# A change to a kernel

A Trainium2 kernel in raw Bass. Each change is traced through the code before it is run; then its result is given, and at the end why.

## The inputs

From the reference program:

~~~python
D_MODEL = 1024
BATCH = 1
SEQ = 256
DEPTH = 1
SSD_HEADS = 16
SSD_HEAD_DIM = 64
SSD_INNER = SSD_HEADS * SSD_HEAD_DIM
SSD_GROUPS = 2
SSD_STATE = 128
SSD_CONV = 4
SSD_CHUNK = 128
CONV_CH = SSD_INNER + 2 * SSD_GROUPS * SSD_STATE
SB_HEADS = 8
SB_HEAD_DIM = 64
SB_INNER = SB_HEADS * SB_HEAD_DIM
SB_BLOCK = 128
N_BRANCH = 2
MEM_LEN = 256
XA_HEADS = 4
XA_HEAD_DIM = 128
XA_INNER = XA_HEADS * XA_HEAD_DIM
N_EXPERTS = 32
TOP_K = 4
D_FF = D_MODEL
SWIGLU_LIMIT = 7.0
SWIGLU_ALPHA = 1.702
MOE_BLOCK = 256
EPS = 1e-6
SPLIT_Z = SSD_INNER
SPLIT_XBC = SPLIT_Z + CONV_CH
SPLIT_DT = SPLIT_XBC + SSD_HEADS
SPLIT_Q = SPLIT_DT + SB_INNER
SPLIT_K = SPLIT_Q + SB_INNER
SPLIT_V = SPLIT_K + SB_INNER
N_IN = SPLIT_V + N_BRANCH * D_MODEL
kernel_name = "hybrid_ssd_stickbreak_moe_block"
~~~

The reference program's inputs, by name, type and shape:

~~~text
x: float32 [1, 256, 1024]
mem: float32 [1, 256, 1024]
g_mix: float32 [1, 1024]
w_in: float32 [1, 1024, 6160]
conv_w: float32 [1, 4, 1536]
conv_b: float32 [1, 1536]
dt_bias: float32 [1, 16]
a_log: float32 [1, 16]
d_skip: float32 [1, 16]
g_ssd: float32 [1, 1024]
w_ssd_out: float32 [1, 1024, 1024]
w_sb_out: float32 [1, 512, 1024]
w_out: float32 [1, 1024, 1024]
g_xattn: float32 [1, 1024]
g_mem: float32 [1, 1024]
w_xq: float32 [1, 1024, 512]
w_xkv: float32 [1, 1024, 1024]
w_xo: float32 [1, 512, 1024]
g_moe: float32 [1, 1024]
w_router: float32 [1, 1024, 32]
b_router: float32 [1, 32]
w_gu: float32 [1, 32, 1024, 2048]
b_gu: float32 [1, 32, 2048]
w_down: float32 [1, 32, 1024, 1024]
b_down: float32 [1, 32, 1024]
g_final: float32 [1024]
~~~

## The kernel

This version passes the check below. Parts that the changes do not touch are left out, as marked.

~~~python
from contextlib import ExitStack
import numpy as np
import concourse.bass as bass
from concourse import mybir
F32 = mybir.dt.float32
F32R = mybir.dt.float32r
BF16 = mybir.dt.bfloat16
U32 = mybir.dt.uint32
I32 = mybir.dt.int32
ALU = mybir.AluOpType
ACT = mybir.ActivationFunctionType
AX = mybir.AxisListType
P = 128
D = 1024
T = 256
TB = T // P
KD = D // P
EPS = 1e-6
H_SSD, PD, NST, GRP = 16, 64, 128, 2
CONV = 4
NCB = (D + 2 * GRP * NST) // P
# ... lines 22 to 24 left out
NE, TOPK, FF = 32, 4, 1024
# ... lines 26 to 34 left out
SW = 512
SLOTS = 64
GE = 4
BODY = 8
NIT = NE // BODY
NPASS = T // SLOTS
# ... lines 41 to 44 left out
GU_PR = KD // 2
EXP_PR = GU_PR + FF // P // 4
# ... lines 47 to 65 left out
CHUNKS = [(n, c) for n, st in enumerate(STRIPES) for c in range(st[3] // 4)]
# ... lines 67 to 69 left out
FRONT_CH = len(CHUNKS)
# ... lines 71 to 74 left out
    before = EMPTIED[:EMPTIED.index(n) + 1]
# ... lines 76 to 107 left out
STEP_PR = BODY * EXP_PR
assert (LAST_RAW % RING_SPLIT, RING_SPLIT, X_SLOT) == (2, 5, 5)
assert STEP_PR % OLD_PAIRS == 0
assert PAIRS == 2 * QUADS and halves_pair(FRONT_CH - 3) == 3 and halves_pair(FRONT_CH - 1) == 5
DN_PR = EXP_PR - GU_PR
MAIN_PR = NE * EXP_PR
def gu_at(n, c):
    return c if n == 0 else n * EXP_PR - DN_PR + c
def dn_at(n, c):
    return (n + 1) * EXP_PR - DN_PR + GU_PR + c if n < NE - 1 else MAIN_PR - DN_PR + c
ONCE = PAIRS
GATHERED_IN = {3: (0, 2, 4, 6), **{n: (2 * (n % GE),) for n in range(GE, NE - GE)}}
# ... lines 120 to 125 stand in the diff
LAST_WHOLE = MAIN_PR // 2 - 11
def home(m):
    return (m - (ONCE < m < SHIFTED)) % PAIRS
def whole(quad):
    return HALVED <= quad <= LAST_WHOLE
def pair_sem(m):
    return home(m) - home(m) % 2 if whole(m // 2) else home(m)
def pair_filled(m):
    if m == ONCE:
        return 16
    return 16 * sum(i != ONCE and pair_sem(i) == pair_sem(m) and not (whole(i // 2) and i % 2)
                    for i in range(m + 1 if not whole(m // 2) else m - m % 2 + 1))
def last_user(m):
    return max(i for i in range(m - m % 2 if whole(m // 2) else m)
# ... lines 140 to 145 stand in the diff
SQUARED = {"x": 1, "y": 5, "mem": 7, "h1": 8, "h2": 10, "final0": 11, "final1": 12}
# ... lines 147 to 153 stand in the diff
    mats = {"w_in": w_in[0], "w_xkv": w_xkv[0], "w_ssd_out": w_ssd_out[0], "w_sb_out": w_sb_out[0],
            "w_out": w_out[0], "w_xq": w_xq[0], "w_xo": w_xo[0]}
    ctx = ExitStack()
    with ctx:
        def sb(name, shape, dt=F32):
            return ctx.enter_context(nc.sbuf_tensor(name, shape, dt))
        def sem(name):
            return ctx.enter_context(nc.semaphore(name))
# ... lines 162 to 169 left out
        nT = sb("nT", [P, KD, T])
# ... lines 171 to 191 left out
        xn = sb("xn", [P, TB, D])
# ... lines 193 to 197 left out
        pcol = sb("pcol", [P, ROWS])
        ident = sb("ident", [P, P])
# ... lines 200 to 210 left out
        ss = sb("ss", [P, 16])
# ... lines 212 to 242 left out
        prow = xbuf[0:ROWS, 0:P]
# ... lines 244 to 260 left out
        hn2 = xn
# ... lines 262 to 268 left out
        bdn = xs[:, 0, 0:SW]
        gfin = xs[:, 1, :]
        xgT = [xs[:].rearrange("p b d -> p (b d)").rearrange("p (k s) -> p k s", k=KD),
               nT]
        gl = xbuf[:, 0:512]
        ul = xbuf[:, 512:1024]
        sg = xbuf[:, 1024:1536]
# ... lines 276 to 281 stand in the diff
        oh4 = scr[:, 2, 0:TB * TOPK * NE].rearrange("p (b j e) -> p b j e", b=TB, j=TOPK)
        ohg = xbuf[:, 2048:2048 + TB * TOPK * NE].rearrange("p (b j e) -> p b j e", b=TB, j=TOPK)
        hotT = scr[:, 3, 2 * P:4 * P].rearrange("p (b t) -> p b t", b=TB)
# ... lines 285 to 298 left out
            return once[:, :, :] if m == ONCE else pair_home(home(m))
        def main_full(m):
            return once_in if m == ONCE else pair_full[pair_sem(m)]
# ... lines 302 to 309 stand in the diff
        chunk_used = sem("chunk_used")
        consts = sem("consts")
        sq_done = sem("sq_done")
        rstd, mean_sq = sem("rstd"), sem("mean_sq")
# ... lines 314 to 320 stand in the diff
        pt_done, pcol_ready = sem("pt_done"), sem("pcol_ready")
        tap_out, conv_done, silu_done = sem("tap_out"), sem("conv_done"), sem("silu_done")
        stripe_out = {"act": sem("stripe_out_act"), "dve": sem("stripe_out_dve"), "conv": conv_done}
        dt_hi, dt_lo, dt_chan, dt_taken = map(sem, ("dt_hi", "dt_lo", "dt_chan", "dt_taken"))
        dt_proj, dt_raw, dt_exp, dt_log, a_ready, da_ready = map(
            sem, ("dt_proj", "dt_raw", "dt_exp", "dt_log", "a_ready", "da_ready"))
        cs_done, cs_exp, cb_done, cbm_ready = map(sem, ("cs_done", "cs_exp", "cb_done", "cbm_ready"))
        xs_tr, xs_out, xdt_ready = sem("xs_tr"), sem("xs_out"), sem("xdt_ready")
        d_ready, seg_done, e_ready, g_ready, ydiag = map(
            sem, ("d_ready", "seg_done", "e_ready", "g_ready", "ydiag"))
        y_taken = sem("y_taken")
# ... lines 332 to 339 stand in the diff
            sem, ("xq_half", "xq_out", "xa_trout_dve", "xo_half", "h2_added", "h2_act", "h2_dve", "wr_ready"))
        rt_done, rt_max, rt_exp, rt_mask, rk_done, rk_ready, gt_out = map(
            sem, ("rt_done", "rt_max", "rt_exp", "rt_mask", "rk_done", "rk_ready", "gt_out"))
        hot_ready, gathered, gather_out = sem("hot_ready"), sem("gathered"), sem("gather_out")
        gl_ready, gu_read, sg_ready, act_ready = map(
            sem, ("gl_ready", "gu_read", "sg_ready", "act_ready"))
        ht_done, ht_out, at_done, at_out, yb_ready, comb_done, y_done, yb_last, up_ready, \
            gatehot_made, sel_ready = map(
# ... lines 348 to 353 stand in the diff
        hn_hi_ready, hn_lo_ready = sem("hn_hi_ready"), sem("hn_lo_ready")
        block = ctx.enter_context(nc.Block())
        def low_part(eng, ops, name, m, tiles=range(KT)):
            eng.wait_ge(slot_full[slot(m)], filled(m))
            for k in tiles:
                eng.wait_ge(hi_ready, hi_count(m, k))
                c = slice(k * SW, (k + 1) * SW)
# ... lines 361 to 366 left out
        def _(sp_):
# ... lines 368 to 374 left out
            def fetch_down(w, e, c, full, tail=None):
                src = w_down[0, bass.ds(e, 1), :, :].rearrange("e (p k) n -> p (e k) n", p=P)[:, 4 * c:4 * c + 4, :]
                dst = w.rearrange("p a (k n) -> p (a k) n", k=2)
                if tail is None:
                    sp_.dma_start(dst, src).then_inc(full, 16)
                else:
                    sp_.dma_start(dst[:, 0:2, :], src[:, 0:2, :]).then_inc(full, 16)
                    sp_.dma_start(dst[:, 2:4, :], src[:, 2:4, :]).then_inc(tail, 16)
# ... lines 383 to 386 left out
            def first_free(q):
                r, late = QUAD_ORDER[q // 2], q % 2
                if r == 0:
                    eng, count = lo_count(LAST_RAW + 1 if late else FRONT_CH - 1)
                    sp_.wait_ge(lo_ready[eng], count)
                elif r == 1 and not late:
                    eng, count = lo_count(LAST_RAW + 2)
                    sp_.wait_ge(lo_ready[eng], count)
                    sp_.wait_ge(chunk_used, products_done(FIRST["xq"]))
                elif r == KV_QUAD and not late:
                    sp_.wait_ge(xa_lg, H_XA)
                    sp_.wait_ge(chunk_used, products_done(FIRST["xv"]))
                    sp_.wait_ge(xa_o, 2)
                elif r == KV_QUAD:
                    sp_.wait_ge(stripe_out["dve"], emptied(FIRST["sb_out"] + 2)[1])
                elif r != SPARE_QUAD:
                    sp_.wait_ge(chunk_used, next(m for m in range(FRONT_CH - SPLIT, FRONT_CH)
                                                 if 2 * r + late == halves_pair(m)) + 1)
            sp_.dma_start(h[:], x[0].rearrange("(b p) d -> p b d", p=P)).then_inc(x_in, 16)
            for row, vec, n in ((ROW_MIX, g_mix, KD), (ROW_XATTN, g_xattn, KD), (ROW_MEM, g_mem, KD),
                                (ROW_SSD, g_ssd, KD), (ROW_CB, conv_b, NCB)):
# ... lines 408 to 413 stand in the diff
                    for eng, count in lo_counts(m - RING_SPLIT).items():
                        sp_.wait_ge(lo_ready[eng], count)
                src = mats[mat][c * 4 * P:(c + 1) * 4 * P, col:col + SW]
                sp_.dma_start(ring_slot(m).rearrange("p (k n) -> p k n", k=4),
                              src.rearrange("(k p) n -> p k n", p=P)).then_inc(slot_full[slot(m)], 16)
                if m == RING_SPLIT - 1:
                    sp_.dma_start(w_dt[:], w_in[0, :, COL_DT:COL_Q].rearrange("(k p) n -> p k n", p=P)
                                  ).then_inc(dtw_in, 16)
                    for i, vec in enumerate((dt_bias, a_log, d_skip)):
                        sp_.dma_start(head_rows[:, i, :], vec[0].partition_broadcast(P)).then_inc(dtw_in, 16)
                if m == RING_SPLIT + 1:
                    sp_.dma_start(wr[:].rearrange("p (c k) n -> p c k n", k=4),
                                  w_router[0].rearrange("(c p k) n -> p c k n", p=P, k=4)).then_inc(late_in, 16)
                    sp_.dma_start(gmoe[:].rearrange("p (c k) -> p c k", k=4),
                                  g_moe[0].rearrange("(c p k) -> p c k", p=P, k=4)).then_inc(late_in, 16)
                    sp_.dma_start(brt[:], b_router[0].partition_broadcast(P)).then_inc(late_in, 16)
                if m == CHUNK_AT[(FIRST["gate"] + 3, 1)]:
                    sp_.wait_ge(ydiag, 8)
                    sp_.wait_ge(xw_ready, 1)
                    sp_.dma_start(memx[:], mem[0].rearrange("(b p) d -> p b d", p=P)).then_inc(mem_in, 16)
                if m == CHUNK_AT[(FIRST["xk"], 0)]:
                    fetch_down(main_pair(dn_at(0, 0)), 0, 0, main_full(dn_at(0, 0)))
                if m == CHUNK_AT[(FIRST["xk"], 1)]:
                    sp_.wait_ge(sb_o, 4)
                    for i in range(4):
                        sp_.dma_start(bgu[quadrant(i), :], b_gu[0, :, i * SW:(i + 1) * SW]).then_inc(moe_in, 16)
                if m == CHUNK_AT[(FIRST["xv"], 0)]:
                    sp_.wait_ge(chunk_used, products_done(FIRST["sb_out"] + 2))
# ... lines 442 to 445 left out
            def pair_free(m):
                if m < dn_at(0, 0):
                    first_free(home(m))
                elif m == ONCE:
                    sp_.wait_ge(seeded, TB)
                    sp_.wait_ge(tr_done, 4 * TR_H2 + 4)
                    sp_.wait_ge(rt_done, TB)
                else:
                    sp_.wait_ge(chunk_used, FRONT_CH + last_user(m) + 1)
# ... lines 455 to 458 left out
            for n in range(2, NE + 1):
                for c in range(GU_PR):
                    if n < NE:
                        m = gu_at(n, c)
                        if not whole(m // 2):
# ... lines 464 to 467 left out
                            fetch_quad(m, n, c)
                if n == NE - 3:
                    sp_.wait_ge(chunk_used, FRONT_CH + gu_at(NE - GE - 1, GU_PR))
# ... lines 471 to 477 stand in the diff
                        if not whole(m // 2):
                            pair_free(m)
                            fetch_down(main_pair(m), n - 1, c, main_full(m),
# ... lines 481 to 484 left out
            def overflow_pairs(it, g):
                for j in range(BODY):
                    for c in range(EXP_PR):
                        m = j * EXP_PR + c
                        sp_.wait_ge(chunk_used, it * STEP_PR + (FRONT_CH + MAIN_PR + m - OLD_PAIRS + 1))
# ... lines 490 to 493 left out
                            fetch_down(w, g * BODY + j, c - GU_PR, full)
            with sp_.If(overflow_cond(sp_)):
                sp_.wait_ge(chunk_used, FRONT_CH + MAIN_PR)
# ... lines 497 to 505 stand in the diff
            sp_.wait_ge(out_sem, 16 * TB)
        @block.gpsimd
        def _(pool):
            def root(name, c0, cols, width, dve_sums=0):
# ... lines 510 to 512 left out
                s = ss[:, c0:c0 + cols]
                nc.gpsimd.tensor_scalar(s, s, 1.0 / width, EPS, ALU.mult, ALU.add).then_inc(mean_sq, 1)
                roots[0] += 1
                pool.wait_ge(mean_sq, roots[0])
                nc.gpsimd.tensor_tensor(s, s, mhalf[:, 0:cols], ALU.pow).then_inc(rstd, 1)
            roots = [0]
            nc.gpsimd.memset(ident[:], 0.0).then_inc(consts, 1)
# ... lines 520 to 523 left out
            nc.gpsimd.affine_select(out=ident[:], in_=ident[:], compare_op=ALU.not_equal, fill=1.0, base=0,
                                    pattern=[[-1, P]], channel_multiplier=1).then_inc(consts, 1)
            for dst, src, pat, cm, op in ((u_incl, ones, 1, -1, ALU.is_ge), (u_strict, ones, 1, -1, ALU.is_gt),
# ... lines 527 to 537 left out
            pool.wait_ge(late_in, 48)
            nc.gpsimd.tensor_tensor(wr[:], wr[:], gmoe[:].unsqueeze(2).broadcast_to([P, KD, NE]),
                                    ALU.mult).then_inc(wr_ready, 1)
            pool.wait_ge(wr_ready, 1)
            for i in range(4):
# ... lines 543 to 545 left out
                nc.gpsimd.tensor_copy(identx[quadrant(i), 0:NPASS * NE].rearrange("p (a e) -> p a e", e=NE),
                                      one.unsqueeze(1).broadcast_to([NE, NPASS, NE])).then_inc(consts, 1)
                pool.wait_ge(consts, 5 + 4 + 2 + 2 * i + 1)
                nc.gpsimd.tensor_copy(identx[quadrant(i), NPASS * NE:], one[:, 0:TABW - NPASS * NE]).then_inc(consts, 1)
# ... lines 550 to 567 left out
        def _(pe):
            mm = nc.tensor.matmul
# ... lines 570 to 591 left out
            def channel_products(n, src, c, b0, tiles):
# ... lines 593 to 609 left out
                i.then_inc(chunk_used, 1)
            def first_products(c, b0, passes):
# ... lines 612 to 628 left out
                i.then_inc(chunk_used, 1)
# ... lines 630 to 643 left out
            def token_products(n, src, c, b0, tiles, blocks=range(TB)):
# ... lines 645 to 658 left out
                if b == TB - 1:
                    i.then_inc(chunk_used, 1)
                elif n == FIRST["xo"] + 1:
                    i.then_inc(xo_half, 1)
            def transposes(n, src):
                for half in range(2):
                    for b in range(TB):
                        if half == 0:
                            pe.wait_ge(normed, NORMED[n])
                        for k in range(4):
                            i = nc.tensor.transpose(ps[:, 4 + 2 * b + half, k * P:(k + 1) * P],
                                                    src[:, b, (4 * half + k) * P:(4 * half + k + 1) * P], ident[:])
                        i.then_inc(tr_done, 1)
            def pair_transposes(src, quarters):
                for j in quarters:
                    for k in (2 * j, 2 * j + 1):
                        for b in range(TB):
                            i = nc.tensor.transpose(ps[:, K_BANK[j], k % 2 * T + b * P:k % 2 * T + (b + 1) * P],
                                                    src[:, b, k * P:(k + 1) * P], ident[:])
                    i.then_inc(tr_done, 1)
            def ones_products(times, bank=2):
                for _ in range(times):
# ... lines 681 to 687 stand in the diff
            pe.wait_ge(normed_act, 1)
            pe.wait_ge(normed, NORMED[TR_X])
            pair_transposes(xn, (0, 1, 2, 3))
            for n in range(3):
# ... lines 692 to 695 left out
            for k in range(KD):
                for q, (w, a) in enumerate(((w_dt_hi, xT_hi), (w_dt_lo, xT_hi), (w_dt_hi, xT_lo))):
                    i = mm(ps[0:H_SSD, 4, 0:T], w[:, k, :], a[:, k, :], start=(k == 0 and q == 0),
# ... lines 699 to 702 left out
            for b in range(TB):
                i = nc.tensor.transpose(ps[:, 4, b * H_SSD:(b + 1) * H_SSD], dtT[:, b * P:(b + 1) * P],
                                        ident[0:H_SSD, 0:H_SSD])
# ... lines 706 to 711 left out
            mm(ps[:, 4, 64:96], l_strict, da, start=True, stop=True).then_inc(cs_done, 1)
# ... lines 713 to 734 left out
            def seg(j):
# ... lines 736 to 740 left out
                mm(ps[:, 6 + j % 2, :], l_strict, dfac[:, j % 2, :], start=True, stop=True).then_inc(seg_done, 1)
# ... lines 742 to 894 left out
            def h_transposes(half, b, bank):
                for k in range(4):
                    i = nc.tensor.transpose(ps[:, bank, k * P:(k + 1) * P], pair_rows(h)[:, b, half, k, :], ident[:])
                i.then_inc(tr_done, 1)
# ... lines 899 to 929 left out
            mm(ps[:, 7, NE:2 * NE], u_strict[:], mask[:, 1, :], start=False, stop=True).then_inc(rk_done, 1)
            pe.wait_ge(moe_in, 64)
            pe.wait_ge(sel_ready, 1)
            bias(0)
            def gather(k0):
                for k in range(2):
                    c = slice((k0 + k) * P, (k0 + k + 1) * P)
                    for b in range(TB):
                        hot = onehot_r[:, b, :, :].rearrange("p e s -> p (e s)")
                        mm(ps[:, 7, k * T:(k + 1) * T], hn_hi[:, b, c], hot, start=(b == 0), stop=False)
                        i = mm(ps[:, 7, k * T:(k + 1) * T], hn_lo[:, b, c], hot, start=False, stop=(b == 1))
                i.then_inc(gathered, 1)
            def first_gather(k0):
# ... lines 943 to 945 left out
                elif k0 > 2:
                    pe.wait_ge(gather_out, k0 // 2 - 1)
                bank = 7 - k0 // 2 % 2
                for k in range(2):
                    for b in range(TB):
                        i = mm(ps[:, bank, k * T:(k + 1) * T], hn2[:, b, (k0 + k) * P:(k0 + k + 1) * P],
                               onehot[:, b, :, :].rearrange("p e s -> p (e s)"), start=(b == 0), stop=(b == 1))
                i.then_inc(gathered, 1)
            def turn_gates():
                pe.wait_ge(rt_mask, 3)
                mm(ps[:, 6, T:T + NE], ones[:], mask[:, 0, :], start=True, stop=False)
                mm(ps[:, 6, T:T + NE], ones[:], mask[:, 1, :], start=False, stop=True).then_inc(rk_done, 1)
                for b in range(TB):
                    for half in range(2):
# ... lines 960 to 978 stand in the diff
                    if with_gathers and k % 2 == 0:
                        pe.wait_ge(gather_out, k // 2 + 1)
                    if k % 2 == 0:
                        full, count, gu = homes(k // 2)
                        pe.wait_ge(full, count)
                    w = gu[:, k % 2, :]
                    for q in range(2):
                        for half in range(2):
                            i = mm(ps[64 * half:64 * half + 64, 4 + q, :],
# ... lines 988 to 990 left out
                    if k % 2:
                        i.then_inc(chunk_used, 1)
                    if with_gathers and k in (1, 3):
# ... lines 994 to 1000 stand in the diff
                    if k % 4 == 0:
                        full, count, w = homes(k // 4)
                        pe.wait_ge(full, count)
                        w = w.rearrange("p a (k n) -> p (a k) n", k=2)
# ... lines 1005 to 1020 stand in the diff
                for c in range(8):
                    for half in range(2):
                        r = slice(64 * half, 64 * half + 64)
                        i = mm(ps[r, 7, c * 64:(c + 1) * 64], actv[r, c * 64:(c + 1) * 64], ident[r, r],
                               start=True, stop=True)
                i.then_inc(at_done, 1)
            def turn_first():
                pe.wait_ge(act_ready, 1)
                turn_act()
                turn_hot(0)
            for n in range(NE):
# ... lines 1032 to 1034 left out
                elif n % GE == 0:
                    pe.wait_ge(gather_out, n + GE)
                gate_up(n % BODY, lambda c, n=n: main_home(gu_at(n, c)), with_gathers=n == 0,
                        between=turn_first if n == 1 else None)
                if n == 0:
                    pe.wait_ge(gu_read, 1)
                    bias(1)
                    continue
                pe.wait_ge(at_out, n)
                ks = GATHERED_IN.get(n, ())
                if n == GE - 1 or ks and n % GE == 0:
                    pe.wait_ge(hot_ready, n // GE + 2)
                if n == GE - 1:
                    pe.wait_ge(hn_lo_ready, 1)
                if ks:
                    gather(ks[0])
                pe.wait_ge(ht_out, n)
# ... lines 1052 to 1061 stand in the diff
                if n < NE - 1:
                    if n % GE == GE - 1:
                        pe.wait_ge(sel_ready, n // GE + 2)
                    pe.wait_ge(gu_read, n + 1)
                    bias((n + 1) % GE)
                if n == 1:
# ... lines 1068 to 1073 stand in the diff
                if n == TURNED_IN:
# ... lines 1075 to 1080 stand in the diff
                    pe.wait_ge(gt_out, 1)
                    pe.wait_ge(rk_ready, 1)
# ... lines 1083 to 1089 stand in the diff
                            it * (16 * STEP_PR // OLD_PAIRS) + 16 * (m // OLD_PAIRS + 1), pair_home(m % OLD_PAIRS))
                for j in range(BODY):
                    n = it * BODY + (NE + j)
                    if j % GE == 0:
                        pe.wait_ge(gather_out, n + GE)
                    gate_up(j, lambda c: over_home(j * EXP_PR + c))
# ... lines 1096 to 1099 left out
                    combine()
                    pe.wait_ge(gather_out, n + (GE + 1))
                    pe.wait_ge(act_ready, n + 1)
                    turn_hot(j)
                    turn_act()
                    if j % GE == GE - 1:
                        pe.wait_ge(sel_ready, it * 2 + (NIT * 2 + j // GE + 2))
                    pe.wait_ge(gu_read, n + 1)
                    bias((j + 1) % GE)
                    pe.wait_ge(ht_out, n + 1)
# ... lines 1110 to 1115 stand in the diff
                        pe.wait_ge(gather_out, NE + j)
                    gather(2 * j)
                pe.wait_ge(sel_ready, NIT * 2 + 1)
                pe.wait_ge(gu_read, NE)
                bias(0)
# ... lines 1121 to 1128 stand in the diff
            count = [0]
            def step(ins):
                count[0] += 1
                ins.then_inc(act_step, 1)
                act.wait_ge(act_step, count[0])
            sq = [0]
            def squares(src, c0):
# ... lines 1136 to 1138 left out
                af(junk[:, 0:src.shape[1]], src, ACT.Square, accum_out=ss[:, c0:c0 + 1]).then_inc(sq_done, 1)
            split = [0]
            def splits_to(last):
                for m in range(split[0], min(last + 1, FRONT_CH)):
                    if m >= SPLIT:
                        act.wait_ge(chunk_used, m - SPLIT + 1)
                    act.wait_ge(slot_full[slot(m)], filled(m))
                    af(w_hi[:, m % SPLIT, :], ring_slot(m), ACT.Copy).then_inc(hi_ready, 1)
                    split[0] = m + 1
            def normalise(dst, src, c0, rstds):
                act.wait_ge(rstd, rstds)
                af(dst[:, 0], src[:, 0], ACT.Copy, scale=ss[:, c0:c0 + 1]).then_inc(normed_act, 1)
            def empty(n, func=ACT.Copy, scale=1.0, ahead=True):
# ... lines 1152 to 1154 left out
                act.wait_ge(chunk_used, products_done(n))
# ... lines 1156 to 1158 left out
                if layout == "channel":
                    src = src.rearrange("p b (c t) -> p (b c) t", t=T)
                    dst = {"q": qT, "k": kT, "xk": xkT, "xq": xqT}[name][:, 0:4, :]
                else:
                    dst = {"v": lambda: v[:, :, :], "xv": lambda: xv,
                           "z": lambda: z[:, :, i * SW:(i + 1) * SW],
                           "gate": lambda: gates[:, :, i * SW:(i + 1) * SW]}[name]()
                return af(dst, src, func, scale=scale).then_inc(stripe_out["act"], 1)
# ... lines 1167 to 1169 left out
            act.wait_ge(x_in, 16)
            squares(h[:, 0, :], 0)
            normalise(xn, h, 0, 1)
            def first_high(tiles):
                act.wait_ge(slot_full[slot(0)], filled(0))
                for k in tiles:
                    c = slice(k * SW, (k + 1) * SW)
                    af(w_hi[:, 0, c], ring_slot(0)[:, c], ACT.Copy).then_inc(hi_ready, 1)
                split[0] = 1
            def high_tiles(tr, hi, gain, quarters, ready):
                for j in quarters:
                    act.wait_ge(tr_done, 4 * tr + j + 1)
# ... lines 1182 to 1191 left out
            act.wait_ge(dtw_in, 64)
            af(w_dt_hi[:], w_dt[:], ACT.Copy).then_inc(dt_hi, 1)
            act.wait_ge(pcol_ready, 1)
            for n in range(3):
                splits_to(products_done(n) + SPLIT - 2)
                act.wait_ge(chunk_used, products_done(n))
                splits_to(products_done(n) + SPLIT - 1)
                for cb in range(4):
                    c = 4 * n + cb
                    src = ps[:, 2 * (n % 2) + cb // 2, (cb % 2) * T:(cb % 2 + 1) * T]
                    af(xcT[:, c, :], src, ACT.Identity, bias=pcol[:, ROW_CB + c:ROW_CB + c + 1],
                       scale=pcol[:, ROW_CW + 3 * NCB + c:ROW_CW + 3 * NCB + c + 1]).then_inc(tap_out, 1)
            act.wait_ge(dt_chan, 1)
            af(dtT, ps[0:H_SSD, 4, 0:T], ACT.Copy).then_inc(dt_taken, 1)
# ... lines 1206 to 1248 left out
            def sb_softplus(pair):
# ... lines 1250 to 1263 left out
                for i in pair:
                    af(sp[i % 2], sp[i % 2], ACT.Ln, bias=1.0).then_inc(sb_log, 1)
            def sb_weights(i):
                act.wait_ge(sb_min, i + 1)
                af(wsb[i % 2], wsb[i % 2], ACT.Exp).then_inc(sb_w, 1)
# ... lines 1269 to 1284 left out
            act.wait_ge(mem_in, 16)
# ... lines 1286 to 1297 left out
            for half in range(2):
                for b in range(TB):
                    act.wait_ge(tr_done, 4 * TR_MERGED + 2 * half + b + 1)
                    af(xT_hi[:, 4 * half:4 * half + 4, b * P:(b + 1) * P],
                       ps[:, 4 + 2 * b + half, :].rearrange("p (k t) -> p k t", k=4),
                       ACT.Copy).then_inc(xhi_ready, 1)
# ... lines 1304 to 1317 left out
            act.wait_ge(chunk_used, products_done(n))
            af(xqT[:, 2:4, :], ps[:, 2 * (n % 2) + 1, :].rearrange("p (c t) -> p c t", t=T), ACT.Copy,
               scale=DX ** -0.5).then_inc(stripe_out["act"], 1)
            for hd in range(H_XA):
                act.wait_ge(xa_max, hd + 1)
                for b in range(TB):
                    u = 2 * hd + b
                    af(prob[:, u, :], ps[:, 4 + hd, b * T:(b + 1) * T], ACT.Exp, bias=xas[:, 0, u:u + 1],
                       scale=ss[:, 8 + b:9 + b], accum_out=xas[:, 1, u:u + 1]).then_inc(xa_exp, 1)
            empty(FIRST["xv"])
            for hd in range(2, H_XA):
                act.wait_ge(xa_tr, hd + 1)
                af(probT[:, hd].rearrange("p m t -> p (m t)"), ps[:, 4 + hd, :], ACT.Copy).then_inc(xa_trout, 1)
            for i in range(2):
                act.wait_ge(xa_o, i + 1)
                af(o_hi[:, 2 * i:2 * i + 2, :].rearrange("p h t -> p (h t)"), ps[:, 4 + i, :],
                   ACT.Copy).then_inc(xa_oout, 1)
            def h2_copy(half, bank):
                act.wait_ge(tr_done, 4 * TR_H2 + 2 * half + 1)
                af(nT[:, 4 * half:4 * half + 4, 0:P], ps[:, bank, :].rearrange("p (k t) -> p k t", k=4),
                   ACT.Copy).then_inc(h2_act, 1)
# ... lines 1339 to 1345 left out
            act.wait_ge(rstd, 5)
            for b in range(TB):
                af(paired(hn2)[:, b], pair_rows(h)[:, b], ACT.Copy, scale=ss[:, 10 + b:11 + b]).then_inc(normed_act, 1)
            for b in range(TB):
                af(ps[:, 2 * b:2 * b + 2, :].rearrange("p a d -> p (a d)"), h[:, b], ACT.Copy).then_inc(seeded, 1)
            act.wait_ge(rt_max, 1)
            for b in range(TB):
                af(g4[:, b, :], top8[:, b, 0:TOPK], ACT.Exp, bias=rsm[:, b:b + 1],
                   accum_out=rsm[:, 2 + b:3 + b]).then_inc(rt_exp, 1)
# ... lines 1355 to 1368 stand in the diff
                    af(hn_hi[:], hn2[:], ACT.Copy).then_inc(hn_hi_ready, 1)
# ... lines 1370 to 1378 stand in the diff
                            n = (p_ * NIT + g) * BODY + j
# ... lines 1380 to 1385 stand in the diff
        @block.vector
        def _(dve):
            V = nc.vector
            count = [0]
            def step(ins):
                count[0] += 1
                ins.then_inc(dve_step, 1)
                dve.wait_ge(dve_step, count[0])
            def squares(dst, src, c0):
                V.tensor_tensor_reduce(out=dst[:, 1, :], in0=src[:, 1, :], in1=src[:, 1, :], scale=1.0, scalar=0.0,
                                       op0=ALU.mult, op1=ALU.add,
                                       accum_out=ss[:, c0 + 1:c0 + 2]).then_inc(sq_dve, 1)
            def normalise(dst, src, c0, blocks=(1,)):
                for b in blocks:
                    V.tensor_scalar(dst[:, b], src[:, b], ss[:, c0 + b:c0 + b + 1], None,
                                    ALU.mult).then_inc(normed, 1)
            dve.wait_ge(x_in, 16)
            squares(xn, h, 0)
            dve.wait_ge(rstd, 1)
            normalise(xn, h, 0)
            dve.wait_ge(pt_done, 1)
            V.tensor_copy(pcol[:], ps[:, 3, 0:ROWS]).then_inc(pcol_ready, 1)
# ... lines 1408 to 1416 left out
            dve.wait_ge(tr_done, 1)
            for k in range(2):
                V.tensor_scalar(xT_hi[:, k, :], ps[:, K_BANK[0], k * T:(k + 1) * T], g_mix_k[:, k:k + 1], None,
                                ALU.mult).then_inc(x_hi_dve, 1)
# ... lines 1421 to 1445 left out
            dve.wait_ge(dtw_in, 64)
# ... lines 1447 to 1451 left out
            V.scalar_tensor_tensor(out=dt4[:, 1], in0=dt4[:, 0], scalar=-1.0, in1=dt4[:, 0],
                                   op0=ALU.mult, op1=ALU.max).then_inc(dt_raw, 1)
# ... lines 1454 to 1457 left out
            V.scalar_tensor_tensor(out=dt4[:, 5], in0=dt4[:, 4], scalar=-1.0, in1=per_head(1),
                                   op0=ALU.mult, op1=ALU.mult).then_inc(da_ready, 1)
            dve.wait_ge(da_ready, 1)
            def d_factor(j):
# ... lines 1462 to 1464 left out
                V.tensor_tensor(dfac[:, j % 2, :].rearrange("p (h l) -> p h l", h=4),
                                u_incl.unsqueeze(1).broadcast_to([P, 4, P]),
                                dt4[:, 5, b, 4 * q:4 * q + 4].unsqueeze(2).broadcast_to([P, 4, P]),
                                ALU.mult).then_inc(d_ready, 1)
# ... lines 1469 to 1682 left out
            def next_onehot(col, ins_sem, dst=onehot_r):
# ... lines 1684 to 1689 left out
            def take_gathered(buf, k0, bank=7):
                g = gmoe[:, k0:k0 + 2].unsqueeze(2).broadcast_to([P, 2, T])
                V.tensor_tensor(buf[:, k0:k0 + 2, :], ps[:, bank, :].rearrange("p (k s) -> p k s", k=2), g,
                                ALU.mult).then_inc(gather_out, 1)
# ... lines 1694 to 1712 left out
            V.memset(yb, 0.0).then_inc(yb_ready, 1)
# ... lines 1714 to 1726 left out
            def activations(n, used):
                dve.wait_ge(chunk_used, used)
                V.tensor_scalar(gl, ps[:, 4, :], LIM, None, ALU.min).then_inc(gl_ready, 1)
                V.tensor_scalar(ul, ps[:, 5, :], LIM, -LIM, ALU.min, ALU.max).then_inc(gu_read, 1)
                dve.wait_ge(gl_ready, n + 1)
                dve.wait_ge(gu_read, n + 1)
                V.scalar_tensor_tensor(out=ul, in0=ul, scalar=1.0, in1=gl, op0=ALU.add,
                                       op1=ALU.mult).then_inc(up_ready, 1)
                dve.wait_ge(up_ready, n + 1)
                dve.wait_ge(sg_ready, n + 1)
                V.tensor_tensor(actv.rearrange("s (k q) -> s k q", k=8), ul.rearrange("s (q k) -> s k q", k=8),
                                sg.rearrange("s (q k) -> s k q", k=8), ALU.mult).then_inc(act_ready, 1)
            def take_down(used, combined):
                dve.wait_ge(chunk_used, used)
                if combined is not None:
                    dve.wait_ge(comb_done, combined)
                return V.tensor_copy(yb, ps[:, 6, :])
            for n in range(NE):
# ... lines 1745 to 1754 left out
                if n > 0:
                    take_down(FRONT_CH + dn_at(n - 1, DN_PR), n - 1 if n > 1 else None).then_inc(yb_ready, 1)
# ... lines 1757 to 1764 left out
            def overflow_experts(it):
                for j in range(BODY):
                    n = it * BODY + (NE + j)
                    take_down(it * STEP_PR + (FRONT_CH + MAIN_PR + j * EXP_PR), n - 1).then_inc(yb_ready, 1)
                    if j % GE == 0:
                        selections(it * 2 + (NIT * 2 + j // GE), n)
                    activations(n, it * STEP_PR + (FRONT_CH + MAIN_PR + j * EXP_PR + GU_PR))
                    dve.wait_ge(gathered, n + GE + 1)
                    take_gathered(xgT[1 - j // GE], 2 * (j % GE))
# ... lines 1774 to 1780 stand in the diff
                with dve.Fori(0, NPASS - 1) as p_:
                    with dve.Fori(0, NIT) as g:
# ... lines 1783 to 1796 stand in the diff
def kernel(**inputs):
    import concourse.bacc as bacc
    from concourse.bass_utils import run_bass_kernel_spmd
# ... lines 1800 to 1809 left out
~~~

## The check

Each version is built for the chip and then run in the instruction-level simulator with its race detector on. The run must end, and the outputs must be finite and agree with the reference within bounds. A version can fail by a data race, a semaphore race, a deadlock, NaN or inf, wrong values, a read of memory that it has not written, or a refusal by the build. The simulator fills memory that was never written with NaN and refuses most reads of bytes that still belong to an earlier tile.

## Change 1, to the kernel above

~~~diff
--- before.py
+++ after.py
@@ -120,6 +120,7 @@
 GATHERS_BY = {n: GE + sum(len(GATHERED_IN.get(i, ())) for i in range(n + 1)) for n in range(NE)}
 TURNED_IN = 6
 BIASED_IN = (29, 30)
+FIN_IN = (28, 29)
 EARLY = [(0, 3), (1, 0), (1, 1), (0, 2), (0, 0), (1, 2), (1, 3)]
 HALVED = 5 * QUADS
 SHIFTED = 2 * HALVED
@@ -140,6 +141,7 @@
                if i != ONCE and (home(i) == home(m) or whole(m // 2) and home(i) // 2 == home(m) // 2))
 TR_X, TR_Y, TR_MEM, TR_MERGED, TR_H1, TR_H2 = range(6)
 NORMED = [1, 3, 5, 7]
+FINAL_RSTD = 6
 WARM = (18, 8, 10)
 XLO = {TR_MERGED: (2, 4)}
 K_BANK = (5, 7, 4, 6)
@@ -147,7 +149,8 @@
 ROW_MIX, ROW_XATTN, ROW_MEM, ROW_SSD = 0, KD, 2 * KD, 3 * KD
 ROW_CW = 4 * KD
 ROW_CB = ROW_CW + CONV * NCB
-ROWS = ROW_CB + NCB
+ROW_FIN = ROW_CB + NCB
+ROWS = ROW_FIN + KD
 def build(nc, x, mem, g_mix, w_in, conv_w, conv_b, dt_bias, a_log, d_skip, g_ssd, w_ssd_out,
           w_sb_out, w_out, g_xattn, g_mem, w_xq, w_xkv, w_xo, g_moe, w_router, b_router,
           w_gu, b_gu, w_down, b_down, g_final, out):
@@ -276,6 +279,9 @@
         actv = xbuf[:, 1536:2048]
         actT = xbuf[:, 2048:2560].rearrange("p (c s) -> p c s", c=8)
         yb = xbuf[:, 2560:3072]
+        nT_flat = nT[:].rearrange("p k t -> p (k t)")
+        actT_last = nT_flat[:, 0:512].rearrange("p (c s) -> p c s", c=8)
+        hotT_last = nT_flat[:, 512:768].rearrange("p (b t) -> p b t", b=TB)
         onehot = scr[:, 0, :].rearrange("p (b e s) -> p b e s", b=TB, e=GE)
         onehot_r = nc.alloc_sbuf_tensor_at("onehot_r", [P, TB, GE, SLOTS], F32R, offset=aligned_of["scr"])
         gatehot = scr[:, 1:3, :].rearrange("p b (e u s) -> p b e u s", e=GE, u=2)
@@ -302,8 +308,9 @@
         def quadrant(i):
             return slice(NE * i, NE * i + NE)
         ps = ctx.enter_context(nc.psum_tensor("ps", [P, 8, 512], F32))
-        x_in, prm_in, dtw_in, mem_in, late_in, moe_in, gf_in = map(
-            sem, ("x_in", "prm_in", "dtw_in", "mem_in", "late_in", "moe_in", "gf_in"))
+        x_in, prm_in, dtw_in, mem_in, late_in, moe_in = map(
+            sem, ("x_in", "prm_in", "dtw_in", "mem_in", "late_in", "moe_in"))
+        fin_done, fin_out = sem("fin_done"), sem("fin_out")
         slot_full = [sem(f"slot_full{i}") for i in range(RING_SPLIT)]
         pair_full = [sem(f"pair_full{i}") for i in range(PAIRS)]
         over_full = [sem(f"over_full{i}") for i in range(OLD_PAIRS)]
@@ -314,7 +321,7 @@
         hi_ready, xhi_ready, xlo_ready = sem("hi_ready"), sem("xhi_ready"), sem("xlo_ready")
         lo_ready = {"dve": sem("lo_ready_dve"), "pool": sem("lo_ready_pool")}
         normed, normed_act, sq_dve = sem("normed"), sem("normed_act"), sem("sq_dve")
-        tr_done, tr_out = sem("tr_done"), sem("tr_out")
+        tr_done = sem("tr_done")
         x_hi, x_hi_dve, x_lo, y_hi, y_lo, m_hi, m_lo, h_hi, h_lo = map(
             sem, ("x_hi", "x_hi_dve", "x_lo", "y_hi", "y_lo", "m_hi", "m_lo", "h_hi", "h_lo"))
         table_in = sem("table_in")
@@ -332,8 +339,8 @@
         xw_ready, st_done, st_out, yoff_done, yoff_taken = map(
             sem, ("xw_ready", "st_done", "st_out", "yoff_done", "yoff_taken"))
         silu_z, gate_sig, y_full = sem("silu_z"), sem("gate_sig"), sem("y_full")
-        sb_lg, sb_exp, sb_log, sb_sp, sb_acc, sb_min, sb_w, sb_wm, sb_o, sb_out = map(
-            sem, ("sb_lg", "sb_exp", "sb_log", "sb_sp", "sb_acc", "sb_min", "sb_w", "sb_wm", "sb_o", "sb_out"))
+        sb_lg, sb_log, sb_sp, sb_acc, sb_min, sb_w, sb_wm, sb_o, sb_out = map(
+            sem, ("sb_lg", "sb_log", "sb_sp", "sb_acc", "sb_min", "sb_w", "sb_wm", "sb_o", "sb_out"))
         xa_lg, xa_max, xa_exp, xa_prob, xa_tr, xa_trout, xa_o, xa_oout, xa_olo = map(
             sem, ("xa_lg", "xa_max", "xa_exp", "xa_prob", "xa_tr", "xa_trout", "xa_o", "xa_oout", "xa_olo"))
         xq_half, xq_out, xa_trout_dve, xo_half, h2_added, h2_act, h2_dve, wr_ready = map(
@@ -348,6 +355,7 @@
             sem, ("ht_done", "ht_out", "at_done", "at_out", "yb_ready", "comb_done", "y_done",
                   "yb_last", "up_ready", "gatehot_made",
                   "sel_ready"))
+        hot_kept = sem("hot_kept")
         dve_step, act_step = sem("dve_step"), sem("act_step")
         out_sem, out_ready = sem("out_sem"), sem("out_ready")
         tail_full, seeded, bdn_in, once_in = sem("tail_full"), sem("seeded"), sem("bdn_in"), sem("once_in")
@@ -408,6 +416,7 @@
                 sp_.dma_start(prow[row:row + n, :], vec[0].rearrange("(k p) -> k p", p=P)).then_inc(prm_in, 16)
             sp_.dma_start(prow[ROW_CW:ROW_CB, :],
                           conv_w[0].rearrange("j (k p) -> (j k) p", p=P)).then_inc(prm_in, 16)
+            sp_.dma_start(prow[ROW_FIN:ROWS, :], g_final.rearrange("(k p) -> k p", p=P)).then_inc(prm_in, 16)
             for m, (n, c) in enumerate(CHUNKS):
                 _, mat, col, _, _, _ = STRIPES[n]
                 if m >= RING_SPLIT:
@@ -471,7 +480,6 @@
                     for half in range(2):
                         sp_.dma_start(bdn[quadrant(half), :], b_down[0, :, half * SW:(half + 1) * SW]
                                       ).then_inc(bdn_in, 16)
-                    sp_.dma_start(gfin, g_final.partition_broadcast(P)).then_inc(gf_in, 16)
                 for c in range(DN_PR):
                     if n >= 2:
                         m = dn_at(n - 1, c)
@@ -497,9 +505,6 @@
                 with sp_.Fori(0, NPASS - 1) as p_:
                     with sp_.Fori(0, NIT) as g:
                         overflow_pairs(p_ * NIT + g, g)
-                sp_.wait_ge(gather_out, NPASS * NE + GE)
-                sp_.wait_ge(chunk_used, FRONT_CH + NPASS * NE * EXP_PR)
-                sp_.dma_start(gfin, g_final.partition_broadcast(P)).then_inc(gf_in, 16)
             for b in range(TB):
                 sp_.wait_ge(out_ready, b + 1)
                 sp_.dma_start(out[0, b * P:(b + 1) * P, :], xn[:, b, :]).then_inc(out_sem, 16)
@@ -681,7 +686,7 @@
                     mm(ps[:, bank, 0:P], ones[:], ones[:], start=True, stop=True)
             pe.wait_ge(consts, 2)
             ones_products(WARM[0])
-            pe.wait_ge(prm_in, 16 * 6)
+            pe.wait_ge(prm_in, 16 * 7)
             pe.wait_ge(consts, 5)
             nc.tensor.transpose(ps[:, 3, 0:ROWS], prow, ident[0:ROWS, 0:ROWS]).then_inc(pt_done, 1)
             ones_products(WARM[1])
@@ -960,19 +965,24 @@
                         t = mm(ps[quadrant(half), 6, b * P:(b + 1) * P], gate_d[:, b, :], ident[:],
                                start=True, stop=True)
                 t.then_inc(rk_done, 1)
-            def combine(done=comb_done, each=False):
+            def combine(done=comb_done, each=False, hot=hotT):
                 for b in range(TB):
                     if b and each:
                         i.then_inc(done, 1)
                     for half in range(2):
                         r = slice(64 * half, 64 * half + 64)
-                        i = mm(ps[:, 2 * b + half, :], hotT[r, b, :], yb[r, :], start=False, stop=False,
+                        i = mm(ps[:, 2 * b + half, :], hot[r, b, :], yb[r, :], start=False, stop=False,
                                skip_group_check=True)
                 i.then_inc(done, 1)
             def down_bias(b):
                 for half in range(2):
                     mm(ps[:, 2 * b + half, :], gateT[quadrant(half), b, :], bdn[quadrant(half), :],
                        start=False, stop=False, skip_group_check=True)
+            def final_gain(half):
+                for c in range(4):
+                    g = pcol[:, ROW_FIN + 4 * half + c:ROW_FIN + 4 * half + c + 1].broadcast_to([P, P])
+                    i = mm(ps[:, 7, c * P:(c + 1) * P], g, ident[:], start=True, stop=True)
+                i.then_inc(fin_done, 1)
             def gate_up(j, homes, with_gathers=False, between=None):
                 xg = xgT[j // GE]
                 for k in range(KD):
@@ -994,7 +1004,7 @@
                         first_gather(k + 3)
                     if between is not None and k == 3:
                         between()
-            def down(homes, tail=False, between=None):
+            def down(homes, tail=False, between=None, turned=actT):
                 for k in range(FF // P):
                     if between is not None and k == 4:
                         between()
@@ -1005,16 +1015,16 @@
                     if tail and k == FF // P - 2:
                         pe.wait_ge(tail_full, 16)
                     for half in range(2):
-                        i = mm(ps[64 * half:64 * half + 64, 6, :], actT[:, k, :],
+                        i = mm(ps[64 * half:64 * half + 64, 6, :], turned[:, k, :],
                                w[:, k % 4, half * 512:(half + 1) * 512],
                                start=(k == 0), stop=(k == FF // P - 1), skip_group_check=True)
                     if k % 4 == 3:
                         i.then_inc(chunk_used, 1)
             def main_home(m):
                 return main_full(m), pair_filled(m), main_pair(m)
-            def turn_hot(j):
+            def turn_hot(j, bank=6):
                 for b in range(TB):
-                    i = nc.tensor.transpose(ps[:, 6, b * P:(b + 1) * P],
+                    i = nc.tensor.transpose(ps[:, bank, b * P:(b + 1) * P],
                                             gatehot[:, b, j % GE].rearrange("p u s -> p (u s)"), ident[:])
                 i.then_inc(ht_done, 1)
             def turn_act():
@@ -1052,10 +1062,18 @@
                 def second_gather():
                     pe.wait_ge(gather_out, GATHERS_BY[n - 1] + 1)
                     gather(ks[1])
-                down(lambda c, n=n: main_home(dn_at(n - 1, c)), between=second_gather if len(ks) > 1 else None)
+                def turn_last():
+                    pe.wait_ge(gu_read, NE)
+                    pe.wait_ge(act_ready, NE)
+                    turn_act()
+                    turn_hot(NE - 1, 4)
+                down(lambda c, n=n: main_home(dn_at(n - 1, c)),
+                     between=turn_last if n == NE - 1 else second_gather if len(ks) > 1 else None)
                 if len(ks) > 2:
                     pe.wait_ge(gather_out, GATHERS_BY[n - 1] + 2)
                     gather(ks[2])
+                if n in FIN_IN:
+                    final_gain(n - FIN_IN[0])
                 if n in BIASED_IN:
                     pe.wait_ge(bdn_in, 32)
                     down_bias(n - BIASED_IN[0])
@@ -1068,6 +1086,8 @@
                     pe.wait_ge(seeded, TB)
                 pe.wait_ge(yb_ready, n + 1)
                 combine()
+                if n == NE - 1:
+                    break
                 if len(ks) > 3:
                     pe.wait_ge(gather_out, GATHERS_BY[n - 1] + 3)
                     gather(ks[3])
@@ -1075,6 +1095,8 @@
                     turn_gates()
                 if ks:
                     pe.wait_ge(gather_out, GATHERS_BY[n])
+                if n in FIN_IN:
+                    pe.wait_ge(fin_out, n - FIN_IN[0] + 1)
                 pe.wait_ge(act_ready, n + 1)
                 turn_act()
                 if n == TURNED_IN:
@@ -1083,7 +1105,7 @@
                 turn_hot(n)
             pe.wait_ge(ht_out, NE)
             pe.wait_ge(at_out, NE)
-            down(lambda c: main_home(dn_at(NE - 1, c)), tail=True)
+            down(lambda c: main_home(dn_at(NE - 1, c)), tail=True, turned=actT_last)
             def overflow_experts(it):
                 def over_home(m):
                     return (over_full[m % OLD_PAIRS],
@@ -1110,6 +1132,7 @@
                     pe.wait_ge(at_out, n + 1)
                     down(lambda c: over_home(j * EXP_PR + GU_PR + c))
             with pe.If(overflow_cond(pe)):
+                pe.wait_ge(hot_kept, 1)
                 pe.wait_ge(hot_ready, NE // GE + 1)
                 for j in range(GE):
                     if j:
@@ -1121,8 +1144,14 @@
                 with pe.Fori(0, NPASS - 1) as p_:
                     with pe.Fori(0, NIT) as g:
                         overflow_experts(p_ * NIT + g)
+                pe.wait_ge(gather_out, NPASS * NE + GE)
+                pe.wait_ge(at_out, NPASS * NE)
+                final_gain(0)
+                pe.wait_ge(fin_out, 3)
+                final_gain(1)
+                pe.wait_ge(hot_kept, 2)
             pe.wait_ge(yb_last, 1)
-            combine(y_done, each=True)
+            combine(y_done, each=True, hot=hotT_last)
         @block.scalar
         def _(act):
             af = nc.scalar.activation
@@ -1355,14 +1384,20 @@
             def gate(n):
                 act.wait_ge(gl_ready, n + 1)
                 af(sg, gl, ACT.Sigmoid, scale=ALPHA).then_inc(sg_ready, 1)
-            def take_hot(n):
+            def take_hot(n, dst=hotT, bank=6):
                 act.wait_ge(ht_done, n + 1)
-                af(hotT.rearrange("p b t -> p (b t)"), ps[:, 6, 0:2 * P], ACT.Copy).then_inc(ht_out, 1)
-            def take_act(n):
+                af(dst.rearrange("p b t -> p (b t)"), ps[:, bank, 0:2 * P], ACT.Copy).then_inc(ht_out, 1)
+            def take_act(n, dst=actT):
                 act.wait_ge(at_done, n + 1)
-                af(actT.rearrange("p c s -> p (c s)"), ps[:, 7, :], ACT.Copy).then_inc(at_out, 1)
+                af(dst.rearrange("p c s -> p (c s)"), ps[:, 7, :], ACT.Copy).then_inc(at_out, 1)
+            def take_gain(i):
+                act.wait_ge(fin_done, i + 1)
+                half = slice(i % 2 * SW, (i % 2 + 1) * SW)
+                af(gfin[:, half], ps[:, 7, :], ACT.Copy).then_inc(fin_out, 1)
             for n in range(NE):
                 gate(n)
+                if n in FIN_IN:
+                    take_gain(n - FIN_IN[0])
                 if n == 2:
                     act.wait_ge(chunk_used, FRONT_CH + ONCE + 1)
                     act.wait_ge(gathered, GE)
@@ -1370,9 +1405,16 @@
                 if n == TURNED_IN:
                     act.wait_ge(rk_done, 3)
                     af(gateT[:].rearrange("p b t -> p (b t)"), ps[0:2 * NE, 6, 0:T], ACT.Copy).then_inc(gt_out, 1)
-                take_act(n)
-                take_hot(n)
+                if n < NE - 1:
+                    take_act(n)
+                    take_hot(n)
+                else:
+                    take_act(n, actT_last)
+                    take_hot(n, hotT_last, 4)
             with act.If(overflow_cond(act)):
+                act.wait_ge(comb_done, NE - 1)
+                act.wait_ge(ht_out, NE)
+                af(hotT, hotT_last, ACT.Copy).then_inc(hot_kept, 1)
                 with act.Fori(1, NPASS) as p_:
                     with act.Fori(0, NIT) as g:
                         for j in range(BODY):
@@ -1380,6 +1422,11 @@
                             gate(n)
                             take_hot(n)
                             take_act(n)
+                act.wait_ge(chunk_used, FRONT_CH + NPASS * NE * EXP_PR)
+                act.wait_ge(ht_out, NPASS * NE)
+                af(hotT_last, hotT, ACT.Copy).then_inc(hot_kept, 1)
+                take_gain(2)
+                take_gain(3)
             for b in range(TB):
                 act.wait_ge(y_done, b + 1)
                 squares(ps[:, 2 * b:2 * b + 2, :].rearrange("p a d -> p (a d)"), 12 + b)
@@ -1774,7 +1821,8 @@
                     if j % GE == GE - 1:
                         next_sel((it * 2 + (NIT * 2 + j // GE + 1)) * GE)
             with dve.If(overflow_cond(dve)):
-                dve.wait_ge(gf_in, 16)
+                dve.wait_ge(fin_out, 2)
+                dve.wait_ge(hot_kept, 1)
                 for j in range(GE):
                     dve.wait_ge(gathered, NE + j + 1)
                     take_gathered(xgT[0], 2 * j)
@@ -1783,14 +1831,16 @@
                         overflow_experts(p_ * NIT + g)
                 dve.wait_ge(chunk_used, FRONT_CH + NPASS * NE * EXP_PR)
                 dve.wait_ge(comb_done, NPASS * NE - 1)
-                dve.wait_ge(gf_in, 32)
+                dve.wait_ge(fin_out, 4)
             take_down(FRONT_CH + NE * EXP_PR, NE - 1).then_inc(yb_last, 1)
             whole = [ps[:, 2 * b:2 * b + 2, :].rearrange("p a d -> p (a d)") for b in range(TB)]
-            dve.wait_ge(gf_in, 16)
+            dve.wait_ge(fin_out, 2)
             for b in range(TB):
-                dve.wait_ge(rstd, 6 + b)
-                V.scalar_tensor_tensor(out=xn[:, b, :], in0=whole[b], scalar=ss[:, 12 + b:13 + b], in1=gfin,
-                                       op0=ALU.mult, op1=ALU.mult).then_inc(out_ready, 1)
+                dve.wait_ge(y_done, b + 1)
+                step(V.tensor_tensor(xn[:, b, :], whole[b], gfin, ALU.mult))
+            for b in range(TB):
+                dve.wait_ge(rstd, FINAL_RSTD + b)
+                V.tensor_scalar(xn[:, b, :], xn[:, b, :], ss[:, 12 + b:13 + b], None, ALU.mult).then_inc(out_ready, 1)
 _INS = ["x", "mem", "g_mix", "w_in", "conv_w", "conv_b", "dt_bias", "a_log", "d_skip", "g_ssd", "w_ssd_out",
         "w_sb_out", "w_out", "g_xattn", "g_mem", "w_xq", "w_xkv", "w_xo", "g_moe", "w_router", "b_router",
         "w_gu", "b_gu", "w_down", "b_down", "g_final"]
~~~

### Trace

1. Hunks in order.
- `FIN_IN = (28, 29)`, `FINAL_RSTD = 6`; `ROWS` grows by 8 (`prow`, `pcol`, bank 3).
- `actT_last`, `hotT_last`: columns 0:512 and 512:768 of flat `nT`, which is `xgT[1]`.
- Semaphores: `gf_in`, `tr_out`, `sb_exp` out; `fin_done`, `fin_out`, `hot_kept` in.
- SP: `g_final` into `prow` on `prm_in`; both `gfin` DMAs and two overflow waits removed.
- PE: `prm_in` 16*7; `final_gain` into bank 7; `turn_last` inside `down(30)` (banks 7, 4); `break` at n=31; `fin_out` wait; last `down` and `combine` read the `_last` views; overflow additions.
- ACT: `take_gain` bank 7 to `gfin`; last takes into `nT`; overflow copies.
- DVE: waits on `fin_out`; the final scale becomes two instructions.

2. Rows. `NCB` = 1536/128 = 12, `ROW_CW` = 32, `ROW_CB` = 80, `ROW_FIN` = 92, `ROWS` = 100, within 128 partitions. The DMAs on `prm_in` are 5 + 1 + 1 = 7, so 112 is the full count. `pcol[p, 92+k]` = `g_final[128k+p]`. The removed `tr_out` and `sb_exp` appear in no printed line; the left-out lines are not judged.

3. Value of `final_gain`. `lhsT[k, m]` = `g_final[128(4*half+c)+k]` for all m; times `ident` gives `out[m, n]` = `g_final[128(4*half+c)+n]`, which is `gfin[:, half*512 + c*128 + n]`. Four `start=True` matmuls share bank 7 in disjoint columns and nothing accumulates, so cleared bits do no harm. The stationary operand has a free step of 0; the Trainium skill does not say whether that is refused, so this stays open as a build risk. PE never waits on `pcol_ready` in the printed lines, but `act.wait_ge(pcol_ready, 1)` precedes ACT increments such as `at_out` that PE meets earlier.

4. Is bank 7 free for `final_gain` at n=28 and 29? `GATHERED_IN` holds 3 and range(4, 28), so `ks` is empty. The last reader is `take_act(n-1)`, met by `pe.wait_ge(at_out, n)`; at n=28 `pe.wait_ge(gather_out, 32)` covers `take_gathered`. The next writer, `turn_act()`, follows `pe.wait_ge(fin_out, 1)` at n=28 and 2 at n=29. ACT runs `gate(28)`, `take_gain(0)`, `take_act(28)`; `fin_done` 1 needs `at_out` 28 and `ht_out` 28, both issued in ACT's trip 27. No cycle forms.

5. Is `gfin` = `xs[:, 1, :]` free at trip 28? It lies in `xgT[0]`, read by `gate_up(j)` with j//4 = 0, last n=24..27 (n%8 = 0..3). `final_gain(0)` follows those matmuls on PE. The Trainium skill, TensorE: Matmul & The Clock Gate, states that matmuls complete in program order, so `fin_done` 1 covers them. DVE writes into `xs` precede those reads. `bdn` is `xs[:, 0, 0:512]`, disjoint. Closed by `act.wait_ge(fin_done, i + 1)`.

6. `turn_last`, bank 7. It runs at k=4 of `down(30)`. The last reader `take_act(30)` is met by `pe.wait_ge(at_out, 31)`; no gather is pending. `act_ready` 32 comes from `activations(31)`. DVE's `take_down` waits for the end of this `down`, `FRONT_CH + dn_at(30, 2)`. Lines 1745 to 1754 are left out; the `take_down` of n-1 stands at the end of trip n with no printed call of `activations` after it, and `bias(n+1)` waits on `gu_read` n+1 before `combine` waits on `yb_ready` n+1, which fits `activations(n)` first. On that order no deadlock arises. `sg_ready` 32 comes from `gate(31)`, ahead of `take_act(31)` on ACT.

7. `turn_last`, bank 4. `turn_hot(31, 4)` overwrites `ps[:, 4, 0:256]`. The reader of bank 4 is `V.tensor_scalar(gl, ps[:, 4, :], ...)` on `gl_ready`. `act_ready` 32 comes from an instruction behind `dve.wait_ge(gl_ready, n + 1)`, so the read has finished. `bias(32)` is skipped by `if n < NE - 1`. `gatehot[:, b, 3]` for group 7 was ready for `turn_hot(28)`; the printed waits do not change. Counts: `at_done` and `ht_done` reach 31 after trips 0..30 and 32 here, matching `take_act(31)` and `take_hot(31)`. ACT reads bank 4 while PE writes bank 6 and banks 0 to 3, never 4.

8. Are the `nT` bytes free? `xgT[1]` is last read by `gate_up(31 % 8 = 7)`, before `turn_act` on PE, so `at_done` 32 orders the ACT write. `down(30)` goes on reading `actT`, and `combine` at n=31 reads `hotT` of expert 30; both stay intact because the last takes go to `nT`. `down(31)` reads `actT_last` after `at_out` 32 and `ht_out` 32; the final `combine` reads `hotT_last` after the same waits.

9. Bank 6 for `down(31)`. The `break` drops `act_ready`, `turn_act` and `turn_hot`. The last reader, `take_down` of expert 30, is met by `pe.wait_ge(yb_ready, 32)` just before `combine()`. `TURNED_IN` = 6 is untouched. `comb_done` still reaches 31.

10. Overflow branch. ACT copies `hotT_last` to `hotT` after `comb_done` 31 and `ht_out` 32. DVE waits on `hot_kept` 1 before any gather lands in `nT`; `actT_last` is covered because `gathered` comes from PE after `down(31)`. `bias(0)` into bank 4 follows `ht_out` 32. At the end `final_gain(0)` follows `gather_out` 132 and `at_out` 128; `final_gain(1)` follows `fin_out` 3. The ACT write into `hotT_last` follows the final `chunk_used` and `ht_out`, with no direct wait on the last `take_gathered` into `nT`: trip j=3 of the last iteration writes `xgT[1][:, 6:8]`, and j=1 writes k 2:4, columns 512:1024. Those are read by `gate_up(4)` behind `gather_out`, then `chunk_used` rises, so the chain holds. The `gfin` writes follow `fin_done` 3, behind `gather_out` 132.

11. Final PSUM reads. The last `combine(y_done, each=True)` raises `y_done` to 1 after banks 0 and 1, and to 2 after banks 2 and 3. ACT: `act.wait_ge(y_done, b + 1)` then `squares(ps[:, 2 * b:2 * b + 2, :]...)`, a 1024-column read of those banks. Before the change DVE read `whole[b]` only after `dve.wait_ge(rstd, 6 + b)`, and `rstd` follows ACT's square through `root`. Now DVE runs `dve.wait_ge(y_done, b + 1)` and `V.tensor_tensor(xn[:, b, :], whole[b], gfin, ALU.mult)`. Does anything order the two readers? The `rstd` wait now comes after both DVE reads, in the second loop. No `sq_done` wait stands before them, and `squares` on ACT waits on nothing from this DVE step in the printed lines; lines 1136 to 1138 are left out, but `dve_step` is private to DVE. For b=0 both engines are released by `y_done` 1 and read banks 0 and 1 on all 128 partitions; for b=1, `y_done` 2 and banks 2 and 3. The Trainium skill, PSUM — Partial Sum Buffer, states that two engines on one bank and quadrant at once collide, a ScalarE read with a VectorE read included, and that colliding readers mostly get wrong data. This is an unordered PSUM bank conflict on every run.

12. Remaining final lines. `step` orders each product before the in-place scale; `rstd` 6 and 7 guard `ss[:, 12+b]`; `out_ready` reaches 1, then 2. Only one tensor input comes from PSUM. The value `y * g * rstd` is unchanged up to rounding.

13. Weighing. The new bank 7, bank 4 and `nT` uses close on quoted waits. The step-0 stationary operand is an open build risk that would be met first, yet no printed line decides it. The certain fault is step 11: ACT and DVE read banks 0 to 3 with only the shared `y_done` wait. The forecast is a data race reported as a PSUM bank conflict; a pass would need the detector to ignore read against read.

Verdict before the run: it fails with a data race (chance of passing: 33 in 100).

### Result

The version failed with a data race.

~~~text
PsumBankConflict: PSUM bank conflict (core 0): Activation READ(ps) and the earlier DVE READ(ps) both use PSUM bank 0, partitions 0-31, and nothing orders them: the earlier instruction is DVE instruction #457 and engine Activation is only synchronized with DVE instructions through #456.
Prior Instruction I-9237 : DVE TensorTensor wait:S[y_done]>=1 out=[dt.float32@xn_set:[[2048, 128], [1, 1024]]] in=[dt.float32@ps_set:[[4096, 128], [1, 1024]], dt.float32@xs_set+1024:[[2048, 128], [1, 1024]]] op=AluOpType.mult  update:S[dve_step]++1
Current Instruction I-7955 : ACT Activation wait:S[sq_done]>=10 out=[dt.bfloat16@junk_set:[[1056, 128], [1, 1024]], dt.float32@ss_set+12:[[16, 128], [1, 1]]] in=[dt.float32@ps_set:[[4096, 128], [1, 1024]], 0, 1, 0] func=ActivationFunctionType.Square  update:S[sq_done]++1
~~~

## Trying a fix

Step 11 found this fault: the Activation Square with `wait:S[sq_done]>=10` and the DVE product #457 with `wait:S[y_done]>=1` both read bank 0. DVE must wait for the square; `SQUARED["final0"] + b`, 11 then 12, supplies that order for each block without delaying `rstd`.

~~~diff
--- before.py
+++ after.py
@@ -1838,4 +1838,5 @@
             for b in range(TB):
                 dve.wait_ge(y_done, b + 1)
+                dve.wait_ge(sq_done, SQUARED["final0"] + b)
                 step(V.tensor_tensor(xn[:, b, :], whole[b], gfin, ALU.mult))
             for b in range(TB):
~~~

The squares of blocks 0 and 1 raise `sq_done` to 11 and 12, as the message's wait for 10 fits, so each product starts after the ACT read of its banks. ACT waits on nothing from these products, so no cycle forms. While DVE reads banks 0 and 1, ACT reads only banks 2 and 3. The product still precedes the `rstd` wait. A second fault in the overflow branch or in left-out lines is the remaining risk. Chance of passing: 88 in 100.

The patched version passed the check.

The run confirms that waiting for `sq_done` 11, then 12, before each product removes the report and leaves the values within bounds; the patched version was not run on a chip. This cures the fault. It gives up only the overlap of a product with the square of its own block. "DVE must wait for the square" is too strong: ACT could wait for the product instead.

## Why change 1 failed

The deciding rule is the one that step 11 takes from the PSUM page: no two engines on one bank and quadrant at once, reads included. Before the change, `dve.wait_ge(rstd, 6 + b)` kept DVE's read behind ACT's square, through `root` and likely a `sq_done` wait in left-out lines. A chip would be harmed too: by that page an overlap raises `PSUM_COLLISION` and colliding readers mostly get wrong data (not run).

The trace in hindsight. Step 11 decided it. Step 10's closure of the `nT` writes holds: the j=1 write goes to `xgT[1]`, which `gate_up(4)` of the same iteration reads behind the `gather_out` wait at j=4. The result settles step 3: the step-0 stationary operand builds. Step 13's doubt is settled too: read against read is reported. The patched version keeps `final_gain`, `turn_last`, the `nT` views and the split final scale. Steps 6, 7 and 11 rested on left-out lines: the order of `activations`, `gatehot`'s readiness, the waits in `squares`. The overflow branch of step 10 may not have run.

To carry over. When a change moves one engine's access to PSUM ahead of a wait that came, even indirectly, from another engine's access to the same bank and quadrant, check what still orders the two, even if both only read. A shared wait on the matmul's semaphore orders each after PE only, and two engines that access one bank and quadrant at the same time collide.
